# A change to a kernel

A Trainium2 kernel in Tile. Each change is traced through the code before it is run; then its result is given, and at the end why.

## The inputs

From the reference program:

~~~python
D_MODEL = 1024
BATCH = 1
SEQ = 1024
DEPTH = 1
HD = 64
QBLK = 128
A_GROUPS = 3
A_HEADS = 8
A_PATTERNS = ((128, 1), (512, 4), (2048, 16))
A_QKV_W = A_GROUPS * A_HEADS * HD
BRANCH_W = A_HEADS * HD
B_HEADS = 8
B_KV = 2
NSA_CMP_BLK = 32
NSA_CMP_STRIDE = 16
NSA_CMP_HIDDEN = 256
NSA_SEL_BLK = 64
NSA_N_SEL = 16
NSA_WINDOW = 512
C_HEADS = 8
C_KV = 2
C_WINDOW = 128
N_BRANCH = 3
DEEPNORM_ALPHA = (2 * DEPTH) ** 0.25
DEEPNORM_BETA = (8 * DEPTH) ** -0.25
LN_EPS = 1e-5
NEG = -1e30
FORCE_SCORE = 1e4
ATTN_SCALE = HD ** -0.5
IN_WIDTHS = (A_QKV_W, A_QKV_W, A_QKV_W, BRANCH_W,
             B_HEADS * HD, B_KV * HD, B_KV * HD, B_KV * HD, B_KV * HD, B_KV * HD, B_KV * HD,
             BRANCH_W, B_HEADS * 3,
             C_HEADS * HD, C_KV * HD, C_KV * HD, BRANCH_W,
             N_BRANCH * D_MODEL)
IN_COLS = sum(IN_WIDTHS)
kernel_name = "hybrid_dilated_nsa_swa_gated_deepnorm"
_drawn_inputs = setup_inputs
def setup_inputs(seed: int = 0) -> dict:
    key = jax.random.key(seed)
    ks = jax.random.split(key, 11)
    x = jax.random.normal(ks[0], (BATCH, SEQ, D_MODEL), jnp.float32)
    w_in = jax.random.normal(ks[1], (DEPTH, D_MODEL, IN_COLS), jnp.float32) * D_MODEL ** -0.5
    b_in = 0.02 * jax.random.normal(ks[2], (DEPTH, IN_COLS), jnp.float32)
    w_cmp1 = jax.random.normal(ks[3], (DEPTH, 2, NSA_CMP_BLK * HD, NSA_CMP_HIDDEN), jnp.float32) * (NSA_CMP_BLK * HD) ** -0.5
    w_cmp2 = jax.random.normal(ks[4], (DEPTH, 2, NSA_CMP_HIDDEN, HD), jnp.float32) * NSA_CMP_HIDDEN ** -0.5
    cmp_pos = 0.02 * jax.random.normal(ks[5], (DEPTH, 2, NSA_CMP_BLK, HD), jnp.float32)
    sinks = 0.5 * jax.random.normal(ks[6], (DEPTH, C_HEADS), jnp.float32)
    w_branch = jax.random.normal(ks[7], (DEPTH, N_BRANCH, BRANCH_W, D_MODEL), jnp.float32) * (BRANCH_W ** -0.5 * DEEPNORM_BETA)
    w_out = jax.random.normal(ks[8], (DEPTH, D_MODEL, D_MODEL), jnp.float32) * (D_MODEL ** -0.5 * DEEPNORM_BETA)
    ln_g = 1.0 + 0.02 * jax.random.normal(ks[9], (DEPTH, D_MODEL), jnp.float32)
    ln_b = 0.02 * jax.random.normal(ks[10], (DEPTH, D_MODEL), jnp.float32)
    return {"x": x, "w_in": w_in, "b_in": b_in, "w_cmp1": w_cmp1, "w_cmp2": w_cmp2,
            "cmp_pos": cmp_pos, "sinks": sinks, "w_branch": w_branch, "w_out": w_out,
            "ln_g": ln_g, "ln_b": ln_b}
def setup_inputs(seed=0):
    import zlib
    import numpy as np
    out = dict(_drawn_inputs(seed))
    spreads = {}
    factors = {'b_in': 8.0, 'cmp_pos': 64.0, 'sinks': 23.617, 'ln_g': 8.107, 'ln_b': 8.315}
    for name, (base, spread) in spreads.items():
        noise = np.random.default_rng([zlib.crc32(name.encode()), seed]).standard_normal(out[name].shape)
        drawn = base * np.exp(spread * noise) if base else spread * noise
        out[name] = __import__('jax').numpy.asarray(drawn.astype(out[name].dtype))
    for name, factor in factors.items():
        out[name] = (out[name] * factor).astype(out[name].dtype)
    return out
~~~

## The kernel

This version passes the check below. Parts that the changes do not touch are left out, as marked.

~~~python
from contextlib import ExitStack
import numpy as np
import concourse.bass as bass
import concourse.tile as tile
from concourse import mybir
from concourse._compat import with_exitstack
F32 = mybir.dt.float32
F32R = mybir.dt.float32r
AF = mybir.ActivationFunctionType
OP = mybir.AluOpType
PSUM = bass.MemoryType.PSUM
P = 128
S = 1024
D = 1024
KT = 8
NB = 8
BIG = 1.0e30
# ... lines 18 to 20 left out
SEL_W, CMP_W = 1024, 120
TILES = {}
# ... lines 23 to 31 left out
    TILES[_x] = _n
# ... lines 33 to 35 left out
        TILES[_x, _p] = _n
# ... lines 37 to 41 left out
NT = _n
# ... lines 43 to 46 left out
    at = dict(zip(names, np.concatenate([[0], np.cumsum(w)[:-1]])))
    cols = np.zeros((NT, P), np.int64)
    i = np.arange(P)
    for key, n in TILES.items():
        if isinstance(key, str):
            cols[n] = at[key] + i
        elif key[0] in ("aq", "ak", "av"):
# ... lines 54 to 61 left out
def _constants():
# ... lines 63 to 66 left out
    sel = np.where(d >= 0, d, BIG).astype(f)
    v = np.arange(P)[None, :]
    far = np.where(v > p, p + 512 - v, BIG).astype(f)
    u = np.arange(CMP_W)[None, :]
    d = p - 16 * (u - 56) - 31
    cmp_ = np.where(d >= 0, d, BIG).astype(f)
    i, r = p % 32, p // 32
    v = np.arange(256)[None, :]
    d = i + 224 - v
    g1 = np.where((d >= 0) & (d <= 128), 4 * d, BIG).astype(f)
    g2 = np.where((d >= 0) & (d <= 512) & (d % 4 == 0), 4 * d, BIG).astype(f)
    d = 4 * i + r + 128 - v
    g0 = np.where((d >= 0) & (d <= 128), d, BIG).astype(f)
    d = p + 128 - v
# ... lines 81 to 88 stand in the diff
B_STRIP = SEL_W + P + CMP_W
TAP = None
# ... lines 91 to 94 left out
def trunk(ctx: ExitStack, tc: tile.TileContext, xt, x, w, wg, bt, bg, w1, w2, pos, sinks, wbr, wout,
          lng, lnb, const, out):
    nc = tc.nc
# ... lines 98 to 199 stand in the diff
            st = ap.tile([P, B_STRIP], F32, tag="strip", name=f"ast{p}{s}")
# ... lines 201 to 207 stand in the diff
        (q0, k0, v0), (q1, k1, v1), (q2, k2, v2) = t[0], t[1], t[2]
        v1, v2 = [v.rearrange("p (r c) d -> p r c d", r=4) for v in (v1, v2)]
# ... lines 210 to 216 stand in the diff
                wid = 32 * (b + 1)
                n0 = 256 if b else 128
                npad = nch * P
# ... lines 220 to 236 stand in the diff
                                     k0[hs, (b + 1) * P - n0:(b + 1) * P], start=True, stop=True)
                    e2 = e[:, :2 * npad].rearrange("p (g c) -> p g c", g=2)
                    if wid < npad:
                        nc.gpsimd.memset(e2[:, :, wid:], BIG)
                    st = strips[s]
                    st2 = st[:, :512].rearrange("p (g c) -> p g c", g=2)
# ... lines 243 to 247 left out
                    nc.vector.tensor_tensor_reduce(
                        e[:, 2 * npad:tot], ps0[:, s, :n0], st[:, 768 - n0:768], 1.0, mn[:, s:s + 1],
                        OP.add, OP.min, mn[:, s:s + 1])
                    nc.scalar.activation(e, e, AF.Exp, bias=mn[:, s:s + 1], scale=-1.0,
# ... lines 252 to 254 left out
                pt0 = []
                for s in range(2):
# ... lines 257 to 264 stand in the diff
                        nc.tensor.transpose(tq[:, j], e[:, (n1 + j) * P:(n1 + j + 1) * P], ident)
                    evac_copy(pts[s][:, bl], tp[:, :n1])
                    z = ap.tile([P, 2, P], F32, tag="pt0", name="apt0", bufs=3)
                    pt0.append(z)
                    evac_copy(z[:, :n0 // P], tq[:, :n0 // P])
# ... lines 270 to 275 left out
            for r in range(4):
                for i, v in enumerate((v1, v2)):
                    for c in range(nch):
                        for s in range(2):
                            nc.tensor.matmul(
                                pvn[64 * s:64 * s + 64, r], v[:, r, c, 64 * s:64 * s + 64],
                                pts[s][:, :, i * nch + c, 32 * r:32 * r + 32], start=False,
                                stop=(r == 3 and i == 1 and c == nch - 1), skip_group_check=True)
            nc.vector.tensor_copy(
                y[:, gb * 512:(gb + 1) * 512].rearrange("p (b i r) -> p b r i", b=4, r=4),
                pvn.rearrange("p r b i -> p b r i"))
# ... lines 287 to 347 stand in the diff
            for j in range(4):
                pp = 4 * c + j
                st = ap.tile([P, 2, 63], F32, tag="cst", name="cst")
                nc.vector.tensor_scalar(
                    st, k2[:, :, pp:pp + 8 * 62 + 1:8], pt[:, pp:pp + 1], None, op0=OP.add)
                nc.tensor.matmul(ph, st.rearrange("p a b -> p (a b)"), wc[:, j], start=(pp == 0), stop=(pp == 15))
        x1 = ap.tile([126, 256], F32, tag="tmp", name="cx", bufs=3)
        nc.scalar.copy(x1, ph)
        x2 = ap.tile([126, 256], F32, tag="tmp", name="cx2", bufs=3)
        nc.vector.tensor_mul(x2, x1, x1)
        nc.vector.tensor_scalar(x2, x2, 0.044715, 1.0, op0=OP.mult, op1=OP.add)
        nc.vector.tensor_mul(x2, x2, x1)
# ... lines 360 to 366 stand in the diff
        nc.vector.tensor_copy(hT, tp)
        wt = ap.tile([P, 2, 64], F32, tag="cw2", name="cw2")
        load(wt, w2[which])
# ... lines 370 to 376 stand in the diff
                                 start=(c == 0), stop=(c == 1), skip_group_check=True)
        t = ap.tile([P, 64], F32, tag="kc", name="kct", bufs=4)
        nc.vector.memset(t, 0.0)
# ... lines 380 to 390 stand in the diff
                                 start=(c == 0 and s == 0), stop=(c == 1), skip_group_check=True)
# ... lines 392 to 425 stand in the diff
        for b in range(NB):
            nsel = (b + 1) * P
            near = min(b + 1, 4) * P
            far = P if b >= 4 else 0
            tot = near + far + 64
            pts = []
            for s in range(2):
                st = strips[s]
# ... lines 434 to 437 left out
                mn = ap.tile([P, 3], F32, tag="mn", name="bmn", bufs=4)
                den = ap.tile([P, 3], F32, tag="den", name="bden", bufs=4)
# ... lines 440 to 455 stand in the diff
                                                   OP.add, OP.min, mn[:, 1:2])
                scores(ps[:, P:P + 64], qs, kc, s, b, slice(0, 64))
                co = 1152 + 56 - 8 * b
                nc.vector.tensor_tensor_reduce(e2[:, near + far:], ps[:, P:P + 64], st[:, co:co + 64], 1.0, INIT,
                                               OP.add, OP.min, mn[:, 2:3])
                parts = ((e2[:, near + far:], 2, 0), (e1[:, :], 0, 1), (e2[:, :near + far], 1, 2))
# ... lines 462 to 465 left out
                nc.vector.tensor_mul(rc, rc, gts[:, b, 3 * h:3 * h + 3])
                for e, i, g in parts:
                    nc.vector.tensor_scalar(e, e, rc[:, g:g + 1], None, op0=OP.mult)
                units = [(e1, j, P) for j in range(b + 1)] + [(e2, j, P) for j in range((near + far) // P)]
                units += [(e2, (near + far) // P, 64)]
# ... lines 471 to 477 stand in the diff
                    if nf:
                        evac_copy(pt[:, u0:u0 + nf], tp[:, :nf])
                    if nf < len(us):
# ... lines 481 to 487 stand in the diff
            for j, v in enumerate(vs):
                for s in range(2):
                    nc.tensor.matmul(pv[64 * s:64 * s + 64, b % 4], v[:, 64 * s:64 * s + 64], pts[s][:, j],
                                     start=(j == 0), stop=False, skip_group_check=True)
            for s in range(2):
                nc.tensor.matmul(pv[64 * s:64 * s + 64, b % 4], vc[:, s], pts[s][:63, len(vs)],
                                 start=False, stop=True, skip_group_check=True)
            if b % 4 == 3:
                nc.vector.tensor_copy(y[:, (b - 3) * P:(b + 1) * P], pv.rearrange("p a b -> p (a b)"))
        tap(f"yb{p}", y)
        store_y(("b", p), y)
    def c_attention(p, qs, ks, v):
# ... lines 500 to 506 stand in the diff
            n = 256 if b else 128
# ... lines 508 to 514 stand in the diff
                e = ap.tile([P, 257], F32, tag="e", name="ce", bufs=3)
                rows.append(e)
                scores(ps[:, s, :n], qs, ks, s, b, slice((b + 1) * P - n, (b + 1) * P))
                nc.vector.tensor_tensor_reduce(e[:, :n], ps[:, s, :n], strips[s][:, 256 - n:256], 1.0,
                                               nsink[:, h:h + 1], OP.add, OP.min, mn[:, s:s + 1])
                nc.vector.tensor_copy(e[:, n:n + 1], nsink[:, h:h + 1])
                nc.scalar.activation(e[:, :n + 1], e[:, :n + 1], AF.Exp, bias=mn[:, s:s + 1], scale=-1.0,
# ... lines 522 to 528 stand in the diff
                for j in range(nk):
                    nc.tensor.transpose(tp[:, s, j], e[:, j * P:(j + 1) * P], ident)
# ... lines 531 to 537 stand in the diff
                                     pt[:, s, j], start=(j == 0), stop=(j == nk - 1), skip_group_check=True)
            if b % 4 == 3:
# ... lines 540 to 606 stand in the diff
                if ib == 2:
                    nc.scalar.copy(mhl[d][0][:, c], mm[:, c])
                    nc.gpsimd.tensor_sub(mhl[d][1][:, c], mm[:, c], mhl[d][0][:, c].bitcast(F32))
# ... lines 610 to 619 stand in the diff
    gb = gslot("lng")
    load(gb, lng.to_broadcast([P, D]))
    bb = gslot("lnb")
    load(bb, lnb.to_broadcast([P, D]))
    for b in range(NB):
        c = slice(b * P, (b + 1) * P)
        xr = gslot(f"xres{b}")
        load(xr, x[c, :])
# ... lines 628 to 634 stand in the diff
                nc.tensor.matmul(ps, mh[:, c], lo[:, ch], start=False, stop=False)
                nc.tensor.matmul(ps, ml[:, c], hi[:, ch], start=False, stop=(k == KT - 1))
            nc.vector.scalar_tensor_tensor(xr[:, ch], xr[:, ch], ALPHA, ps, op0=OP.mult, op1=OP.add,
                                           accum_out=sm[:, h:h + 1])
        mu = ep.tile([P, 4], F32, tag="mu", name="mu")
        nc.vector.tensor_add(mu[:, 0:1], sm[:, 0:1], sm[:, 1:2])
        nc.vector.tensor_scalar(mu[:, 1:2], mu[:, 0:1], -1.0 / D, None, op0=OP.mult)
        sq = gslot(f"sq{b}")
        nc.scalar.activation(sq, xr, AF.Square, bias=mu[:, 1:2], scale=1.0, accum_out=mu[:, 2:3])
        v_ = ep.tile([P, 4], F32, tag="vv", name="vv")
# ... lines 645 to 664 left out
def layout(inputs):
    g = {k: np.asarray(v) for k, v in inputs.items()}
    x = np.ascontiguousarray(g["x"][0])
    cols, gate = _columns()
    w_in, b_in = g["w_in"][0], g["b_in"][0]
    perm = np.concatenate([np.where(np.arange(P) < 64, 64 * p + np.arange(P), 64 * (p + 3) + np.arange(P))
                           for p in range(4)])
    wbr = np.stack([g["w_branch"][0, 0], g["w_branch"][0, 1][perm], g["w_branch"][0, 2][perm]])
    a = {
# ... lines 674 to 682 stand in the diff
        "sinks": g["sinks"].reshape(1, 8),
        "wbr": np.ascontiguousarray(wbr.reshape(3, 4, P, 8, P).transpose(0, 3, 2, 1, 4)).reshape(3, 8, P, 512),
        "wout": np.ascontiguousarray(g["w_out"][0].reshape(KT, P, D)),
        "lng": g["ln_g"].reshape(1, D),
        "lnb": g["ln_b"].reshape(1, D),
        "const": _constants(),
# ... lines 689 to 696 left out
~~~

## The check

Each version is built for the chip and then run in the instruction-level simulator with its race detector on. The run must end, and the outputs must be finite and agree with the reference within bounds. A version can fail by a data race, a semaphore race, a deadlock, NaN or inf, wrong values, a read of memory that it has not written, or a refusal by the build. The simulator fills memory that was never written with NaN and refuses most reads of bytes that still belong to an earlier tile. Tile gives a tile its slot at its first write; tiles of one tag take their slots in the order in which the code first writes them, while other ready work may be reordered; a deadlock over slots is found when the kernel is built.

## Change 1, to the kernel above

~~~diff
--- before.py
+++ after.py
@@ -81,8 +81,9 @@
     c = np.where((d >= 0) & (d <= 127), d, BIG).astype(f)
     ident = np.eye(P, dtype=f)
     rows = (p >= 31).astype(f)
-    return np.concatenate([ident, rows, sel, far, cmp_, g1, g2, g0, c], axis=1)
-C_ID, C_ROW, C_SEL = 0, 128, 129
+    summ = ((np.arange(P)[:, None] % 32) == np.arange(24)[None, :]).astype(f)
+    return np.concatenate([ident, rows, summ, sel, far, cmp_, g1, g2, g0, c], axis=1)
+C_ID, C_ROW, C_SUM, C_SEL = 0, 128, 129, 153
 C_A = C_SEL + SEL_W + P + CMP_W
 C_C = C_A + 768
 C_ALL = C_C + 256
@@ -98,102 +99,205 @@
     a_slope = [float(2.0 ** (-8.0 * (i + 1) / 24)) for i in range(24)]
     b_slope = [float(2.0 ** -(i + 1)) for i in range(8)]
     cpool = ctx.enter_context(tc.tile_pool(name="cpool", bufs=1))
-    wpool = ctx.enter_context(tc.tile_pool(name="wpool", bufs=2))
-    psum = ctx.enter_context(tc.tile_pool(name="psum", bufs=2, space=PSUM))
+    psum = ctx.enter_context(tc.tile_pool(name="psum", bufs=8, space=PSUM))
     dram = ctx.enter_context(tc.tile_pool(name="dram", bufs=1, space=bass.MemoryType.DRAM))
-    con = cpool.tile([P, C_ALL], F32, name="con")
-    ident = con[:, C_ID:C_ID + P]
+    ident = cpool.tile([P, P], F32, name="ident")
     btile = cpool.tile([P, NT], F32, name="btile")
-    btq = cpool.tile([P, NT], F32, name="btq")
-    bth = cpool.tile([P, NT], F32, name="bth")
-    xh = [cpool.tile([P, S], F32R, tag=f"xh{k}", name=f"xh{k}") for k in range(KT)]
-    xl = [cpool.tile([P, S], F32R, tag=f"xl{k}", name=f"xl{k}") for k in range(KT)]
     sink = cpool.tile([P, 8], F32, name="sink")
     nsink = cpool.tile([P, 8], F32, name="nsink")
+    gts = cpool.tile([P, 8, 24], F32, name="gts")
+    rowm = cpool.tile([P, 1], F32, name="rowm")
     ydram = {}
-    engs = [nc.sync]
-    def load(dst, src, e=0):
-        engs[e % len(engs)].dma_start(out=dst, in_=src)
-    def load_x(k):
-        raw = wpool.tile([P, S], F32, tag="raw", name=f"xr{k}", bufs=3)
-        load(raw, xt[k])
-        nc.scalar.copy(xh[k], raw)
-        nc.vector.tensor_sub(xl[k], raw, xh[k].bitcast(F32))
-    def weights(src, n, name, q=1024):
-        raw = wpool.tile([P, q], F32, tag="raw", name=f"wr_{name}", bufs=3)
-        hi = wpool.tile([P, q], F32R, tag="whi", name=f"wh_{name}")
-        lo = wpool.tile([P, q], F32R, tag="wlo", name=f"wl_{name}")
-        load(raw, src)
-        nc.scalar.copy(hi, raw)
-        nc.gpsimd.tensor_sub(lo, raw, hi.bitcast(F32))
-        return hi, lo
-    def product(ps, hi, lo, mh, ml, m=P, nk=KT):
-        for k in range(nk):
-            h, l = hi[:, k * m:(k + 1) * m], lo[:, k * m:(k + 1) * m]
-            nc.tensor.matmul(ps, h, mh[k], start=(k == 0), stop=False)
-            nc.tensor.matmul(ps, h, ml[k], start=False, stop=False)
-            nc.tensor.matmul(ps, l, mh[k], start=False, stop=(k == nk - 1))
-    def halves(ts, h):
-        return [t[:, h * 512:(h + 1) * 512] for t in ts]
-    def dense(key, evac):
-        n = TILES[key]
-        hi, lo = weights(w[n], n, f"d{n}")
-        for h in range(2):
-            ps = psum.tile([P, 512], F32, tag="dn", name=f"dn{n}_{h}")
-            product(ps, hi, lo, halves(xh, h), halves(xl, h))
-            evac(h, ps)
-        return n
-    def scaled(o, ps, n, eng=None):
-        nc.scalar.activation(o, ps, AF.Identity, bias=btq[:, n:n + 1], scale=-0.125)
-    def biased(o, ps, n):
-        nc.scalar.activation(o, ps, AF.Identity, bias=btile[:, n:n + 1], scale=1.0)
+    hdram = {}
+    def load(dst, src):
+        nc.sync.dma_start(out=dst, in_=src)
+    def store(dst, src):
+        nc.sync.dma_start(out=dst, in_=src)
     cnt = {"ev": 0}
     def evac_copy(o, i):
         cnt["ev"] += 1
-        if cnt["ev"] % 2:
+        if cnt["ev"] % 3:
             nc.scalar.copy(o, i)
         else:
             nc.vector.tensor_copy(o, i)
-    att = tc.tile_pool(name="att", bufs=2)
-    ap = att.__enter__()
-    def slot(name, dt=F32, shape=(P, 1024)):
-        return ap.tile(list(shape), dt, tag="g", name=name, bufs=11)
+    def mm3(ps, hi, lo, mh, ml, first, last):
+        n = len(mh)
+        for k in range(n):
+            h, l = hi[:, k * P:(k + 1) * P], lo[:, k * P:(k + 1) * P]
+            nc.tensor.matmul(ps, h, mh[k], start=(first and k == 0), stop=False, skip_group_check=True)
+            nc.tensor.matmul(ps, h, ml[k], start=False, stop=False, skip_group_check=True)
+            nc.tensor.matmul(ps, l, mh[k], start=False, stop=(last and k == n - 1), skip_group_check=True)
+    XOPS = ("b11", "b21", "t2", "t1", "b22", "t3", "t4")
+    dpool = tc.tile_pool(name="dpool", bufs=2)
+    dp = dpool.__enter__()
+    xh = {o: [dp.tile([P, 512], F32R, name=f"xh_{o}{j}", bufs=1) for j in range(4)] for o in XOPS}
+    xl = {o: [dp.tile([P, 512], F32R, name=f"xl_{o}{j}", bufs=1) for j in range(4)] for o in XOPS}
+    wgt = dp.tile([P, KT, 32], F32, tag="raw", name="wgt", bufs=2)
+    load(wgt, wg)
+    gsum = [psum.tile([P, 512], F32, tag="ps", name=f"gs{h}") for h in range(2)]
+    for j in range(4):
+        r1 = dp.tile([P, S], F32, tag="out", name=f"xr1{j}", bufs=4)
+        r2 = dp.tile([P, S], F32, tag="out", name=f"xr2{j}", bufs=4)
+        load(r1, xt[j])
+        load(r2, xt[4 + j])
+        for k, r in ((j, r1), (4 + j, r2)):
+            for h in range(2):
+                g = k % 4
+                nc.tensor.matmul(gsum[h][32 * g:32 * g + 32], wgt[:, k], r[:, h * 512:(h + 1) * 512],
+                                 start=(k < 4), stop=(k >= 4), skip_group_check=True, tile_position=(0, 32 * g))
+        v = {"b11": r1[:, :512], "b21": r2[:, :512], "b22": r2[:, 512:]}
+        b12 = r1[:, 512:]
+        for o in ("t1", "t2", "t3", "t4"):
+            v[o] = dp.tile([P, 512], F32, tag="st", name=f"x{o}{j}", bufs=4)
+        def xsplit(o, j=j, v=v):
+            nc.scalar.copy(xh[o][j], v[o])
+            nc.vector.tensor_sub(xl[o][j], v[o], xh[o][j].bitcast(F32))
+        xsplit("b11")
+        nc.gpsimd.tensor_sub(v["t1"], b12, v["b11"])
+        nc.gpsimd.tensor_sub(v["t2"], v["b22"], v["t1"])
+        xsplit("t2")
+        xsplit("t1")
+        xsplit("b21")
+        nc.gpsimd.tensor_sub(v["t3"], v["b22"], b12)
+        nc.gpsimd.tensor_sub(v["t4"], v["b21"], v["t2"])
+        xsplit("t3")
+        xsplit("b22")
+        xsplit("t4")
+    load(btile, bt)
+    def small_setup():
+        load(ident, const[:, C_ID:C_ID + P])
+        load(rowm, const[:, C_ROW:C_ROW + 1])
+        load(sink, sinks.to_broadcast([P, 8]))
+        nc.vector.tensor_scalar(nsink, sink, -1.0, None, op0=OP.mult)
+    def gates_b():
+        selm = dp.tile([P, 24], F32, tag="sel", name="selm", bufs=1)
+        load(selm, const[:, C_SUM:C_SUM + 24])
+        bgb = dp.tile([P, 24], F32, tag="sel2", name="bgb", bufs=1)
+        load(bgb, bg.to_broadcast([P, 24]))
+        gx = dp.tile([P, S], F32, tag="out", name="gx", bufs=4)
+        for h in range(2):
+            nc.scalar.copy(gx[:, h * 512:(h + 1) * 512], gsum[h])
+        gp = psum.tile([P, 8, 24], F32, tag="ps", name="gp")
+        for b in range(8):
+            nc.tensor.matmul(gp[:, b], gx[:, b * P:(b + 1) * P], selm, start=(b == 0), stop=(b == 7),
+                             skip_group_check=True)
+        nc.vector.tensor_tensor(gts, gp, bgb[:, None, :].to_broadcast([P, 8, 24]), op=OP.add)
+        nc.scalar.activation(gts, gts, AF.Tanh, scale=0.5)
+        nc.vector.tensor_scalar(gts, gts, 0.5, 0.5, op0=OP.mult, op1=OP.add)
+        nc.vector.tensor_scalar(gts[:, 0, 0:24:3], gts[:, 0, 0:24:3], rowm, None, op0=OP.mult)
+    def dense_pair(k1, k2):
+        n1, n2 = TILES[k1], TILES[k2]
+        raw = dp.tile([P, 2, 1024], F32, tag="raw", name=f"w{n1}", bufs=2)
+        load(raw[:, 0], w[n1])
+        load(raw[:, 1], w[n2])
+        if k1[0] in ("aq", "bq", "cq"):
+            nc.vector.tensor_scalar(raw, raw, -0.125, None, op0=OP.mult)
+            b1, b2 = btq[:, n1:n1 + 1], btq[:, n2:n2 + 1]
+        else:
+            b1, b2 = btile[:, n1:n1 + 1], btile[:, n2:n2 + 1]
+        v = {"a11": raw[:, 0, :512], "a12": raw[:, 0, 512:], "a22": raw[:, 1, 512:]}
+        a21 = raw[:, 1, :512]
+        for o in ("s1", "s2", "s3", "s4"):
+            v[o] = dp.tile([P, 512], F32, tag="st", name=f"{o}_{n1}", bufs=4)
+        hi, lo = {}, {}
+        def split(o):
+            hi[o] = dp.tile([P, 512], F32R, tag="wop", name=f"h{o}_{n1}", bufs=20)
+            lo[o] = dp.tile([P, 512], F32R, tag="wop", name=f"l{o}_{n1}", bufs=20)
+            nc.scalar.copy(hi[o], v[o])
+            nc.gpsimd.tensor_sub(lo[o], v[o], hi[o].bitcast(F32))
+        split("a11")
+        nc.vector.tensor_add(v["s1"], a21, v["a22"])
+        nc.vector.tensor_sub(v["s2"], v["s1"], v["a11"])
+        nc.vector.tensor_sub(v["s3"], v["a11"], a21)
+        nc.vector.tensor_sub(v["s4"], v["a12"], v["s2"])
+        for o in ("s2", "s1", "a12", "s3", "s4", "a22"):
+            split(o)
+        ps = [psum.tile([P, 512], F32, tag="ps", name=f"dn{n1}_{i}") for i in range(5)]
+        tm = {o: dp.tile([P, 512], F32, tag="tm", name=f"{o}{n1}", bufs=6) for o in ("c1", "c2", "c5", "c3")}
+        def prod(i, a, b, first, last):
+            mm3(ps[i], hi[a], lo[a], xh[b], xl[b], first, last)
+        o1 = dp.tile([P, S], F32, tag="out", name=f"o{n1}", bufs=4)
+        o2 = dp.tile([P, S], F32, tag="out", name=f"o{n2}", bufs=4)
+        def half(o, h, key, src):
+            if folded(key):
+                return (o.rearrange("p (r c) -> p c r", r=4)[:, h * 128:(h + 1) * 128],
+                        src.rearrange("p (c r) -> p c r", r=4))
+            return o[:, h * 512:(h + 1) * 512], src
+        prod(0, "a11", "b11", True, True)
+        nc.scalar.copy(tm["c1"], ps[0])
+        prod(1, "s2", "t2", True, True)
+        nc.vector.tensor_add(tm["c2"], ps[1], tm["c1"])
+        prod(2, "s1", "t1", True, True)
+        nc.scalar.activation(tm["c5"], ps[2], AF.Identity, bias=b2, scale=1.0)
+        prod(0, "a12", "b21", False, True)
+        d, e = half(o1, 0, k1, ps[0])
+        nc.scalar.activation(d, e, AF.Identity, bias=b1, scale=1.0)
+        prod(3, "s3", "t3", True, True)
+        nc.vector.tensor_add(tm["c3"], ps[3], tm["c2"])
+        d, e = half(o2, 1, k2, tm["c3"])
+        nc.gpsimd.tensor_add(d, e, half(o2, 1, k2, tm["c5"])[1])
+        prod(2, "s4", "b22", False, True)
+        d, e = half(o1, 1, k1, ps[2])
+        nc.vector.scalar_tensor_tensor(d, e, b1, half(o1, 1, k1, tm["c2"])[1], op0=OP.add, op1=OP.add)
+        prod(4, "a22", "t4", True, True)
+        d, e = half(o2, 0, k2, ps[4])
+        nc.vector.scalar_tensor_tensor(d, e, b2, half(o2, 0, k2, tm["c3"])[1], op0=OP.add, op1=OP.add)
+        for k, o in ((k1, o1), (k2, o2)):
+            if k[0] == "av" or k in ("bsv", "bwv", "cv"):
+                v_ = dp.tile([P, 8, P], F32, tag="out", name="vt", bufs=4)
+                to_tokens(o, v_)
+                o = v_.rearrange("p a b -> p (a b)")
+            elif k[0] == "aq" and k[2] == 0:
+                q_ = dp.tile([P, S], F32, tag="out", name="qt", bufs=4)
+                for h in range(2):
+                    c = slice(512 * h, 512 * h + 512)
+                    nc.scalar.copy(q_[:, c].rearrange("p (b r i) -> p b r i", b=4, r=4),
+                                   o[:, c].rearrange("p (b i r) -> p b r i", b=4, r=4))
+                o = q_
+            hdram[k] = dram.tile([P, S], F32, name=f"h{TILES[k]}")
+            store(hdram[k], o)
+    def folded(key):
+        return key[0] in ("aq", "ak", "av") and key[2] > 0
     def to_tokens(vt, v):
         for h in range(2):
-            tp = psum.tile([P, 4, P], F32, tag="tr", name="tv")
+            tp = psum.tile([P, 4, P], F32, tag="ps", name="tv")
             for j in range(4):
                 nc.tensor.transpose(tp[:, j], vt[:, (4 * h + j) * P:(4 * h + j + 1) * P], ident)
             evac_copy(v[:, 4 * h:4 * h + 4], tp)
+    btq = cpool.tile([P, NT], F32, name="btq")
+    nc.vector.tensor_scalar(btq, btile, -0.125, None, op0=OP.mult)
+    pairs = [(("cq", 0), ("cq", 1)), (("cq", 2), ("cq", 3)), ("ck", "cv")]
+    for p in (0, 2):
+        for g in range(3):
+            pairs += [((t, p, g), (t, p + 1, g)) for t in ("aq", "ak", "av")]
+    pairs += [("bck", "bcv"), ("bsk", "bwk"), ("bsv", "bwv"), (("bq", 0), ("bq", 1)), (("bq", 2), ("bq", 3))]
+    for br in "abc":
+        pairs += [((br + "g", p), (br + "g", p + 1)) for p in (0, 2)]
+    for b in range(3):
+        pairs += [(("mg", b, d), ("mg", b, d + 1)) for d in range(0, 8, 2)]
+    for i, (k1, k2) in enumerate(reversed(pairs)):
+        dense_pair(k1, k2)
+        if i == 0:
+            small_setup()
+        if i == 1:
+            gates_b()
+    dpool.__exit__(None, None, None)
+    att = tc.tile_pool(name="att", bufs=2)
+    ap = att.__enter__()
+    con = ap.tile([P, C_ALL - C_SEL], F32, name="con", bufs=1)
+    load(con, const[:, C_SEL:])
+    def slot(name, dt=F32, shape=(P, 1024)):
+        return ap.tile(list(shape), dt, tag="g", name=name, bufs=26)
+    def fetch(key, name, shape=(P, 1024)):
+        t = slot(name, shape=shape)
+        load(t if len(shape) == 2 else t.rearrange("p a b -> p (a b)"), hdram[key])
+        return t
     def store_y(key, y):
         ydram[key] = dram.tile([P, S], F32, name="y_%s%d" % key)
-        nc.sync.dma_start(out=ydram[key], in_=y)
-    def a_dense(p):
-        t = {}
-        for g in range(3):
-            q = slot(f"aq{p}{g}")
-            k = slot(f"ak{p}{g}")
-            n = TILES["aq", p, g]
-            def evq(h, ps, q=q, n=n):
-                scaled(q[:, h * 512:(h + 1) * 512].rearrange("p (b r i) -> p b r i", b=4, r=4),
-                       ps.rearrange("p (b i r) -> p b r i", b=4, r=4), n)
-            dense(("aq", p, g), evq)
-            n = TILES["ak", p, g]
-            def evk(h, ps, k=k, n=n, g=g):
-                if g == 0:
-                    biased(k[:, h * 512:(h + 1) * 512], ps, n)
-                else:
-                    biased(k.rearrange("p (r c) -> p r c", r=4)[:, :, h * 128:(h + 1) * 128],
-                           ps.rearrange("p (c r) -> p r c", r=4), n)
-            dense(("ak", p, g), evk)
-            vt = slot(f"avt{p}{g}")
-            n = TILES["av", p, g]
-            def evv(h, ps, k=vt, n=n, g=g):
-                evk(h, ps, k, n, g)
-            dense(("av", p, g), evv)
-            v = slot(f"av{p}{g}", shape=(P, 8, P))
-            to_tokens(vt, v)
-            t[g] = (q, k, v)
-        return t
+        store(ydram[key], y)
+    def a_load(p):
+        return {g: (fetch(("aq", p, g), f"aq{p}{g}"), fetch(("ak", p, g), f"ak{p}{g}"),
+                    fetch(("av", p, g), f"av{p}{g}", (P, 8, P))) for g in range(3)}
     def a_attention(p, t):
         strips = []
         for s in range(2):
@@ -201,7 +305,7 @@
             h = 2 * p + s
             for i, g in enumerate((1, 2, 0)):
                 nc.vector.tensor_scalar(st[:, 256 * i:256 * i + 256],
-                                        con[:, C_A + 256 * i:C_A + 256 * i + 256],
+                                        con[:, C_A - C_SEL + 256 * i:C_A - C_SEL + 256 * i + 256],
                                         a_slope[8 * g + h], None, op0=OP.mult)
             strips.append(st)
         y = slot(f"ya{p}")
@@ -210,7 +314,7 @@
         for gb in range(2):
             nch = gb + 1
             pts = [ap.tile([P, 4, 2 * nch, P], F32, tag="pt", name=f"apt{p}{gb}{s}", bufs=3) for s in range(2)]
-            pv = psum.tile([P, 4, P], F32, tag="pv", name=f"apv{p}{gb}", bufs=1)
+            pv = psum.tile([P, 4, P], F32, tag="ps", name=f"apv{p}{gb}")
             pvn = pv.rearrange("p r (b i) -> p r b i", b=4)
             for bl in range(4):
                 b = 4 * gb + bl
@@ -220,17 +324,17 @@
                 tot = 2 * npad + n0
                 mn = ap.tile([P, 2], F32, tag="mn", name="amn", bufs=4)
                 den = ap.tile([P, 2], F32, tag="den", name="aden", bufs=4)
-                ps0 = psum.tile([P, 2, 256], F32, tag="s", name="as0", bufs=3)
+                ps0 = psum.tile([P, 2, 256], F32, tag="ps", name="as0")
                 rows = []
                 for s in range(2):
                     hs = slice(64 * s, 64 * s + 64)
                     e = ap.tile([P, tot], F32, tag="e", name="ae", bufs=3)
                     rows.append(e)
-                    ps = psum.tile([P, 2, 256], F32, tag="s", name="as1", bufs=3)
+                    ps = psum.tile([P, 2, 256], F32, tag="ps", name="as1")
                     for i, (q, k) in enumerate(((q1, k1), (q2, k2))):
                         for r in range(4):
                             nc.tensor.matmul(ps[32 * r:32 * r + 32, i, :wid],
-                                             q[hs, b * P + 32 * r:b * P + 32 * r + 32],
+                                             q[hs, 256 * r + 32 * b:256 * r + 32 * b + 32],
                                              k[hs, 256 * r:256 * r + wid], start=True, stop=True,
                                              tile_position=(64 * s, 32 * r))
                     nc.tensor.matmul(ps0[:, s, :n0], q0[hs, b * P:(b + 1) * P],
@@ -257,8 +361,8 @@
                     e = rows[s]
                     nc.vector.tensor_scalar(e, e, rc[:, s:s + 1], None, op0=OP.mult)
                     n1 = 2 * nch
-                    tp = psum.tile([P, 4, P], F32, tag="tr", name="atp")
-                    tq = psum.tile([P, 2, P], F32, tag="tr", name="atq") if nch == 2 else tp[:, 2:4]
+                    tp = psum.tile([P, 4, P], F32, tag="ps", name="atp")
+                    tq = psum.tile([P, 2, P], F32, tag="ps", name="atq") if nch == 2 else tp[:, 2:4]
                     for j in range(n1):
                         nc.tensor.transpose(tp[:, j], e[:, j * P:(j + 1) * P], ident)
                     for j in range(n0 // P):
@@ -287,61 +391,40 @@
         tap(f"ya{p}", y)
         store_y(("a", p), y)
     def qstack(key, name):
-        n = TILES[key]
+        t = fetch(key, name)
         qs = [slot(f"{name}{s}", F32R) for s in range(2)]
-        def ev(h, ps):
-            t = ap.tile([P, 512], F32, tag="tmp", name="qt", bufs=3)
-            scaled(t, ps, n)
-            c = slice(h * 512, (h + 1) * 512)
-            for s in range(2):
-                a, b = slice(64 * s, 64 * s + 64), slice(64 - 64 * s, 128 - 64 * s)
-                nc.vector.tensor_copy(qs[s][a, c], t[a])
-                nc.vector.tensor_sub(qs[s][b, c], t[a], qs[s][a, c].bitcast(F32))
-        dense(key, ev)
-        return qs
-    def split_k(t, ks, kl, c):
         for s in range(2):
             a, b = slice(64 * s, 64 * s + 64), slice(64 - 64 * s, 128 - 64 * s)
-            nc.vector.tensor_copy(ks[s][a, c], t[a])
-            nc.scalar.copy(ks[s][b, c], t[a])
-            nc.vector.tensor_sub(kl[a, c], t[a], ks[s][a, c].bitcast(F32))
+            nc.scalar.copy(qs[s][a], t[a])
+            nc.gpsimd.tensor_sub(qs[s][b], t[a], qs[s][a].bitcast(F32))
+        return qs
+    def split_k(t, ks, kl):
+        for s in range(2):
+            a, b = slice(64 * s, 64 * s + 64), slice(64 - 64 * s, 128 - 64 * s)
+            nc.vector.tensor_copy(ks[s][a], t[a])
+            nc.scalar.copy(ks[s][b], t[a])
+            nc.gpsimd.tensor_sub(kl[a], t[a], ks[s][a].bitcast(F32))
     def kstack(key):
-        n = TILES[key]
+        t = fetch(key, key)
         ks = [slot(f"{key}{s}", F32R) for s in range(2)]
         kl = slot(f"{key}l", F32R)
-        def ev(h, ps):
-            t = ap.tile([P, 512], F32, tag="tmp", name="kt", bufs=3)
-            biased(t, ps, n)
-            split_k(t, ks, kl, slice(h * 512, (h + 1) * 512))
-        dense(key, ev)
+        split_k(t, ks, kl)
         return ks, kl
-    def vtokens(key):
-        n = TILES[key]
-        vt = slot(f"{key}t")
-        dense(key, lambda h, ps: biased(vt[:, h * 512:(h + 1) * 512], ps, n))
-        v = slot(key, shape=(P, 8, P))
-        to_tokens(vt, v)
-        return v
     def scores(ps, qs, ks, s, b, cols):
         kk, kl = ks
         hs = slice(64 * s, 64 * s + 64)
         nc.tensor.matmul(ps, qs[s][:, b * P:(b + 1) * P], kk[s][:, cols], start=True, stop=False)
         nc.tensor.matmul(ps, qs[s][hs, b * P:(b + 1) * P], kl[hs, cols], start=False, stop=True)
     def b_compress(which):
-        key = ("bck", "bcv")[which]
-        n = TILES[key]
+        kt = fetch(("bck", "bcv")[which], f"kt{which}")
         k2 = slot(f"k2{which}", shape=(P, 2, 512))
         pt = ap.tile([P, 16], F32, tag="pos", name=f"pos{which}")
         load(pt, pos[which])
-        def ev(h, ps):
-            p2 = ps.rearrange("p (m o) -> p o m", o=2)
+        for s in range(2):
             for o in range(2):
-                for s in range(2):
-                    a = slice(64 * s, 64 * s + 64)
-                    nc.scalar.activation(k2[64 * o:64 * o + 64, s, 256 * h:256 * h + 256], p2[a, o],
-                                         AF.Identity, bias=btile[a, n:n + 1], scale=1.0)
-        dense(key, ev)
-        ph = psum.tile([126, 256], F32, tag="s", name=f"ph{which}", bufs=3)
+                (nc.scalar.copy if o else nc.vector.tensor_copy)(
+                    k2[64 * o:64 * o + 64, s], kt[64 * s:64 * s + 64, o::2])
+        ph = psum.tile([126, 256], F32, tag="ps", name=f"ph{which}")
         for c in range(4):
             wc = slot(f"w1_{which}{c}", shape=(P, 4, 256))
             load(wc, w1[which, c])
@@ -360,7 +443,7 @@
         th = ap.tile([126, 256], F32, tag="tmp", name="cth", bufs=3)
         nc.scalar.activation(th, x2, AF.Tanh, scale=float(np.sqrt(2.0 / np.pi)))
         nc.vector.scalar_tensor_tensor(x1, th, 1.0, x1, op0=OP.add, op1=OP.mult)
-        tp = psum.tile([P, 2, 126], F32, tag="tr", name="ctp")
+        tp = psum.tile([P, 2, 126], F32, tag="ps", name="ctp")
         for c in range(2):
             nc.tensor.transpose(tp[:, c], x1[:, c * P:(c + 1) * P], ident[:126, :126])
         hT = ap.tile([P, 2, 126], F32, tag="cst", name="chT")
@@ -370,7 +453,7 @@
         return hT, wt
     def b_kcmp():
         hT, wt = b_compress(0)
-        po = psum.tile([P, 64], F32, tag="s", name="pkc", bufs=3)
+        po = psum.tile([P, 64], F32, tag="ps", name="pkc")
         for s in range(2):
             for c in range(2):
                 nc.tensor.matmul(po[64 * s:64 * s + 64, :63], wt[:, c], hT[:, c, 63 * s:63 * s + 63],
@@ -380,11 +463,11 @@
         nc.vector.tensor_scalar(t[:, :63], po[:, :63], 0.5, None, op0=OP.mult)
         ks = [ap.tile([P, 64], F32R, tag="kc", name=f"kc{s}", bufs=4) for s in range(2)]
         kl = ap.tile([P, 64], F32R, tag="kc", name="kcl", bufs=4)
-        split_k(t, ks, kl, slice(0, 64))
+        split_k(t, ks, kl)
         return ks, kl
     def b_vcmp():
         hT, wt = b_compress(1)
-        po = psum.tile([63, 2, 64], F32, tag="s", name="pvc", bufs=3)
+        po = psum.tile([63, 2, 64], F32, tag="ps", name="pvc")
         for s in range(2):
             for c in range(2):
                 nc.tensor.matmul(po[:, s], hT[:, c, 63 * s:63 * s + 63], wt[:, c],
@@ -392,34 +475,11 @@
         v = ap.tile([63, 2, 64], F32, tag="vc", name="vc", bufs=1)
         nc.vector.tensor_scalar(v, po, 0.5, None, op0=OP.mult)
         return v
-    def b_gates():
-        raw = wpool.tile([P, 192], F32, tag="raw", name="wr_g", bufs=3)
-        hi = wpool.tile([P, 192], F32R, tag="whi", name="wh_g")
-        lo = wpool.tile([P, 192], F32R, tag="wlo", name="wl_g")
-        load(raw, wg)
-        nc.scalar.copy(hi, raw)
-        nc.gpsimd.tensor_sub(lo, raw, hi.bitcast(F32))
-        bgt = ap.tile([24, 1], F32, tag="bgt", name="bgt", bufs=1)
-        load(bgt, bg)
-        bgh = ap.tile([24, 1], F32, tag="bgh", name="bgh", bufs=1)
-        nc.vector.tensor_scalar(bgh, bgt, 0.5, None, op0=OP.mult)
-        th = slot("gth", shape=(24, 1024))
-        for h in range(2):
-            ps = psum.tile([24, 512], F32, tag="dn", name="dng")
-            product(ps, hi, lo, halves(xh, h), halves(xl, h), m=24)
-            nc.scalar.activation(th[:, h * 512:(h + 1) * 512], ps, AF.Tanh, bias=bgh, scale=0.5)
-        tp = psum.tile([P, 8, 24], F32, tag="tr", name="gtp")
-        for b in range(8):
-            nc.tensor.transpose(tp[:, b], th[:, b * P:(b + 1) * P], ident[:24, :24])
-        g = ap.tile([P, 8, 24], F32, tag="gts", name="gts", bufs=1)
-        nc.vector.tensor_scalar(g, tp, 0.5, 0.5, op0=OP.mult, op1=OP.add)
-        nc.vector.tensor_scalar(g[:, 0, 0:24:3], g[:, 0, 0:24:3], con[:, C_ROW:C_ROW + 1], None, op0=OP.mult)
-        return g
     def b_attention(p, qs, kse, kwi, kc, vse, vwi, vc, gts):
         strips = []
         for s in range(2):
             st = ap.tile([P, B_STRIP], F32, tag="strip", name=f"bst{p}{s}")
-            nc.vector.tensor_scalar(st, con[:, C_SEL:C_SEL + B_STRIP], b_slope[p + 4 * s], None, op0=OP.mult)
+            nc.vector.tensor_scalar(st, con[:, 0:B_STRIP], b_slope[p + 4 * s], None, op0=OP.mult)
             strips.append(st)
         y = slot(f"yb{p}")
         pv = None
@@ -440,16 +500,16 @@
                 init = INIT
                 for c in range(0, nsel, 512):
                     n = min(512, nsel - c)
-                    ps = psum.tile([P, 512], F32, tag="s", name="bs1", bufs=3)
+                    ps = psum.tile([P, 512], F32, tag="ps", name="bs1")
                     scores(ps[:, :n], qs, kse, s, b, slice(c, c + n))
                     nc.vector.tensor_tensor_reduce(e1[:, c:c + n], ps[:, :n], st[:, so + c:so + c + n], 1.0, init,
                                                    OP.add, OP.min, mn[:, 0:1])
                     init = mn[:, 0:1]
-                ps = psum.tile([P, 512], F32, tag="s", name="bs2", bufs=3)
+                ps = psum.tile([P, 512], F32, tag="ps", name="bs2")
                 scores(ps[:, :near], qs, kwi, s, b, slice((b + 1) * P - near, (b + 1) * P))
                 nc.vector.tensor_tensor_reduce(e2[:, :near], ps[:, :near], st[:, 1024 - near:1024], 1.0, INIT,
                                                OP.add, OP.min, mn[:, 1:2])
-                ps = psum.tile([P, 512], F32, tag="s", name="bs3", bufs=3)
+                ps = psum.tile([P, 512], F32, tag="ps", name="bs3")
                 if far:
                     scores(ps[:, :P], qs, kwi, s, b, slice((b - 4) * P, (b - 3) * P))
                     nc.vector.tensor_tensor_reduce(e2[:, near:near + P], ps[:, :P], st[:, 1024:1152], 1.0, mn[:, 1:2],
@@ -471,7 +531,7 @@
                 pt = ap.tile([P, 16, P], F32, tag="pt", name="bpt", bufs=3)
                 for u0 in range(0, len(units), 4):
                     us = units[u0:u0 + 4]
-                    tp = psum.tile([P, 4, P], F32, tag="tr", name="btp")
+                    tp = psum.tile([P, 4, P], F32, tag="ps", name="btp")
                     for j, (e, k, n) in enumerate(us):
                         nc.tensor.transpose(tp[:n, j], e[:, k * P:k * P + n], ident)
                     nf = sum(n == P for _, _, n in us)
@@ -481,7 +541,7 @@
                         evac_copy(pt[:64, u0 + nf], tp[:64, nf])
                 pts.append(pt)
             if b % 4 == 0:
-                pv = psum.tile([P, 4, P], F32, tag="pv", name="bpv", bufs=1)
+                pv = psum.tile([P, 4, P], F32, tag="ps", name="bpv")
             vs = [vse[:, j] for j in range(b + 1)]
             vs += [vwi[:, b + 1 - near // P + j] for j in range(near // P)]
             vs += [vwi[:, b - 4]] if far else []
@@ -500,7 +560,7 @@
         strips = []
         for s in range(2):
             st = ap.tile([P, B_STRIP], F32, tag="strip", name=f"cst{p}{s}")
-            nc.vector.tensor_scalar(st[:, :256], con[:, C_C:C_C + 256], b_slope[p + 4 * s], None, op0=OP.mult)
+            nc.vector.tensor_scalar(st[:, :256], con[:, C_C - C_SEL:C_C - C_SEL + 256], b_slope[p + 4 * s], None, op0=OP.mult)
             strips.append(st)
         y = slot(f"yc{p}")
         for b in range(NB):
@@ -508,7 +568,7 @@
             nk = n // P
             den = ap.tile([P, 2], F32, tag="den", name="cden", bufs=4)
             mn = ap.tile([P, 2], F32, tag="mn", name="cmn", bufs=4)
-            ps = psum.tile([P, 2, 256], F32, tag="s", name="cs", bufs=3)
+            ps = psum.tile([P, 2, 256], F32, tag="ps", name="cs")
             rows = []
             for s in range(2):
                 h = p + 4 * s
@@ -522,7 +582,7 @@
                                      accum_out=den[:, s:s + 1])
             rc = ap.tile([P, 2], F32, tag="rc", name="crc", bufs=4)
             nc.vector.reciprocal(rc, den)
-            tp = psum.tile([P, 2, 2, P], F32, tag="tr", name="ctp")
+            tp = psum.tile([P, 2, 2, P], F32, tag="ps", name="ctp")
             for s in range(2):
                 e = rows[s]
                 nc.vector.tensor_scalar(e[:, :n], e[:, :n], rc[:, s:s + 1], None, op0=OP.mult)
@@ -531,7 +591,7 @@
             pt = ap.tile([P, 2, 2, P], F32, tag="pt", name="cpt", bufs=3)
             evac_copy(pt[:, :, :nk], tp[:, :, :nk])
             if b % 4 == 0:
-                pv = psum.tile([P, 4, P], F32, tag="pv", name="cpv", bufs=1)
+                pv = psum.tile([P, 4, P], F32, tag="ps", name="cpv")
             for j in range(nk):
                 for s in range(2):
                     nc.tensor.matmul(pv[64 * s:64 * s + 64, b % 4], v[:, b + 1 - nk + j, 64 * s:64 * s + 64],
@@ -540,67 +600,55 @@
                 nc.vector.tensor_copy(y[:, (b - 3) * P:(b + 1) * P], pv.rearrange("p a b -> p (a b)"))
         tap(f"yc{p}", y)
         store_y(("c", p), y)
-    load(btile, bt)
-    nc.vector.tensor_scalar(btq, btile, -0.125, None, op0=OP.mult)
-    nc.vector.tensor_scalar(bth, btile, 0.5, None, op0=OP.mult)
-    for k in range(KT):
-        load_x(k)
-    load(con, const)
-    load(sink, sinks.to_broadcast([P, 8]))
-    nc.vector.tensor_scalar(nsink, sink, -1.0, None, op0=OP.mult)
-    ks = kstack("ck")
-    v = vtokens("cv")
+    ks, v = kstack("ck"), fetch("cv", "cv", (P, 8, P))
     for p in range(4):
         c_attention(p, qstack(("cq", p), f"cq{p}"), ks, v)
     for p in range(4):
-        a_attention(p, a_dense(p))
+        a_attention(p, a_load(p))
     kc, vc = b_kcmp(), b_vcmp()
-    gts = b_gates()
     kse, kwi = kstack("bsk"), kstack("bwk")
-    vse, vwi = vtokens("bsv"), vtokens("bwv")
+    vse, vwi = fetch("bsv", "bsv", (P, 8, P)), fetch("bwv", "bwv", (P, 8, P))
     for p in range(4):
         b_attention(p, qstack(("bq", p), f"bq{p}"), kse, kwi, kc, vse, vwi, vc, gts)
     att.__exit__(None, None, None)
     ep = ctx.enter_context(tc.tile_pool(name="ep", bufs=2))
-    def gslot(name, dt=F32):
-        return ep.tile([P, S], dt, tag="g", name=name, bufs=24)
+    def gslot(name, dt=F32, bufs=30):
+        return ep.tile([P, S], dt, tag="g", name=name, bufs=bufs)
     merged = [None] * 8
     mhl = [None] * 8
     for ib, br in enumerate("cab"):
         bi = "abc".index(br)
         yh, yl = [], []
         for p in range(4):
-            yr = gslot(f"yr{br}{p}")
+            yr, gr = gslot(f"yr{br}{p}"), gslot(f"gr{br}{p}")
             load(yr, ydram[br, p])
-            n = TILES[br + "g", p]
+            load(gr, hdram[br + "g", p])
             h_, l_ = gslot(f"yh{br}{p}", F32R), gslot(f"yl{br}{p}", F32R)
             yh.append(h_)
             yl.append(l_)
-            def ev(h, ps, yr=yr, n=n, h_=h_, l_=l_):
-                c = slice(h * 512, (h + 1) * 512)
-                t = ep.tile([P, 512], F32, tag="t", name="gt", bufs=4)
-                nc.scalar.activation(t, ps, AF.Tanh, bias=bth[:, n:n + 1], scale=0.5)
-                nc.vector.scalar_tensor_tensor(t, t, 1.0, yr[:, c], op0=OP.add, op1=OP.mult)
-                u = ep.tile([P, 512], F32, tag="t", name="gu", bufs=4)
-                nc.vector.scalar_tensor_tensor(u, ps, btile[:, n:n + 1], t, op0=OP.add, op1=OP.mult)
-                nc.vector.tensor_scalar(t, u, 0.25, None, op0=OP.mult)
-                nc.vector.tensor_copy(h_[:, c], t)
-                nc.gpsimd.tensor_sub(l_[:, c], t, h_[:, c].bitcast(F32))
-            dense((br + "g", p), ev)
+            t = gslot(f"gt{br}{p}")
+            nc.scalar.activation(t, gr, AF.Tanh, scale=0.5)
+            nc.vector.scalar_tensor_tensor(t, t, 1.0, yr, op0=OP.add, op1=OP.mult)
+            nc.vector.scalar_tensor_tensor(t, t, 0.25, gr, op0=OP.mult, op1=OP.mult)
+            nc.scalar.copy(h_, t)
+            nc.gpsimd.tensor_sub(l_, t, h_.bitcast(F32))
         for d in range(8):
-            n = TILES["mg", bi, d]
             th = gslot(f"th{br}{d}")
-            def ev(h, ps, th=th, n=n):
-                nc.scalar.activation(th[:, h * 512:(h + 1) * 512], ps, AF.Tanh, bias=bth[:, n:n + 1], scale=0.5)
-            dense(("mg", bi, d), ev)
-            hi, lo = weights(wbr[bi, d], 0, f"b{bi}{d}", q=512)
+            load(th, hdram["mg", bi, d])
+            nc.scalar.activation(th, th, AF.Tanh, scale=0.5)
+            raw = ep.tile([P, 512], F32, tag="wr", name=f"wr{br}{d}", bufs=3)
+            hi = ep.tile([P, 512], F32R, tag="wh", name=f"wh{br}{d}", bufs=2)
+            lo = ep.tile([P, 512], F32R, tag="wl", name=f"wl{br}{d}", bufs=2)
+            load(raw, wbr[bi, d])
+            nc.scalar.copy(hi, raw)
+            nc.gpsimd.tensor_sub(lo, raw, hi.bitcast(F32))
             mm = gslot(f"m{br}{d}")
             if ib == 2:
                 mhl[d] = gslot(f"mh{d}", F32R), gslot(f"ml{d}", F32R)
             for h in range(2):
                 c = slice(h * 512, (h + 1) * 512)
-                ps = psum.tile([P, 512], F32, tag="dn", name="dbr")
-                product(ps, hi, lo, halves(yh, h), halves(yl, h), nk=4)
+                ps = psum.tile([P, 512], F32, tag="ps", name="dbr")
+                mm3(ps, hi, lo, [t[:, c] for t in yh], [t[:, c] for t in yl], True, True)
                 nc.vector.scalar_tensor_tensor(mm[:, c], th[:, c], 1.0, ps, op0=OP.add, op1=OP.mult)
                 if ib:
                     nc.gpsimd.tensor_add(mm[:, c], mm[:, c], merged[d][:, c])
@@ -610,10 +658,9 @@
             merged[d] = mm
     wo = []
     for k in range(KT):
-        raw = wpool.tile([P, S], F32, tag="raw", name=f"wor{k}", bufs=3)
+        raw = gslot(f"wor{k}")
         load(raw, wout[k])
-        hi = cpool.tile([P, S], F32R, tag=f"xh{k}", name=f"woh{k}")
-        lo = cpool.tile([P, S], F32R, tag=f"xl{k}", name=f"wol{k}")
+        hi, lo = gslot(f"woh{k}", F32R), gslot(f"wol{k}", F32R)
         nc.scalar.copy(hi, raw)
         nc.vector.tensor_sub(lo, raw, hi.bitcast(F32))
         wo.append((hi, lo))
@@ -628,7 +675,7 @@
         sm = ep.tile([P, 4], F32, tag="sm", name="sm")
         for h in range(2):
             ch = slice(h * 512, (h + 1) * 512)
-            ps = psum.tile([P, 512], F32, tag="dn", name="do")
+            ps = psum.tile([P, 512], F32, tag="ps", name="do")
             for k in range(KT):
                 (mh, ml), (hi, lo) = mhl[k], wo[k]
                 nc.tensor.matmul(ps, mh[:, c], hi[:, ch], start=(k == 0), stop=False)
@@ -674,9 +721,9 @@
         "xt": np.ascontiguousarray(x.T).reshape(KT, P, S),
         "x": x,
         "w": np.ascontiguousarray(w_in[:, cols].reshape(KT, P, NT, P).transpose(2, 1, 0, 3)).reshape(NT, P, KT * P),
-        "wg": np.ascontiguousarray(w_in[:, gate].reshape(KT, P, 24).transpose(1, 0, 2)).reshape(P, KT * 24),
+        "wg": np.pad(w_in[:, gate].reshape(KT, P, 24).transpose(1, 0, 2), ((0, 0), (0, 0), (0, 8))),
         "bt": np.ascontiguousarray(b_in[cols].T),
-        "bg": b_in[gate].reshape(24, 1),
+        "bg": b_in[gate].reshape(1, 24),
         "w1": np.ascontiguousarray(g["w_cmp1"][0].reshape(2, 4, 4, P, 256).transpose(0, 1, 3, 2, 4)),
         "w2": np.ascontiguousarray(g["w_cmp2"][0].reshape(2, 2, P, 64).transpose(0, 2, 1, 3)),
         "pos": np.ascontiguousarray(g["cmp_pos"][0].reshape(2, 16, P).transpose(0, 2, 1)),
~~~

### Trace

1. The hunks, in order.
- Constants: `summ` [128,24] is inserted and C_SEL becomes 153.
- Setup: `wpool` goes; PSUM becomes one tag "ps" with 8 banks. `dpool` holds split x operands, gate sums `gsum`, and weight tags "raw", "wop", "st", "tm", "out". `dense_pair` makes two tiles with seven half products and stores them in `hdram`.
- `ap` opens later: `con` starts at C_SEL, "g" has 26 slots, and `fetch` reads `hdram`.
- `a_attention`: strip offsets, q index `256 * r + 32 * b`, PSUM tags.
- `qstack`, `split_k`, `kstack`, `b_compress`: full-width, some subtractions on GpSimd.
- `b_gates` removed; `b_attention` and `c_attention` change offsets and PSUM tags.
- Tail: `ep` tag "g" goes from 24 to 30 slots; gates come from `hdram`; `woh`/`wol` move from `cpool` to `gslot`.
- `layout`: `wg` padded to [128,8,32], `bg` [1,24].

2. Constants. Ident is columns 0..127, rows 128, summ 129..152, sel from 153. `con` loads `const[:, C_SEL:]`, 1024+128+120+768+256 = 2296 columns, which equals C_ALL - C_SEL. The strips read from 0, C_A - C_SEL and C_C - C_SEL. These offsets agree.

3. Gate sums. k=0 writes quadrant 0 with start, and k=4 adds there; k=3 and k=7 use quadrant 3. The Trainium skill's PSUM page says a start clears bits per bank and quadrant, so quadrants do not disturb each other. The padding makes each write 32 rows, so `gx` copies only written rows. `selm` sums rows p%32. `gp` starts only at b=0; the other columns find clear bits and overwrite. Gate values are right.

4. Are the seven products right? T1=B12-B11, T2=B22-T1, T3=B22-B12, T4=B21-T2; S1=A21+A22, S2=S1-A11, S3=A11-A21, S4=A12-S2. c1=A11B11, c2=c1+S2T2, c3=c2+S3T3. C11=c1+A12B21. C12=c2+S1T1+S4B22. C21=c3+A22T4, whose sign fits the reversed T4. C22=c3+c5. Each output gets its bias once: c5 carries b2, and `ps[2]` itself stays unbiased. `prod(0, "a12", "b21", False, True)` adds to bits left set by the first product, after the tracked copy to c1. Correct.

5. Folded order: o[256r+c] holds token 4c+r, and the new q slice 256r+32b+i gives token 128b+4i+r, the old one. For g=0 the `q_` copy makes the (b r i) order. In `b_compress`, `kt[..., o::2]` gives token 2m+o, as before. These match.

6. `dpool` space in bytes: x operands 56×2048=114688; raw 16384; out 16384; st 8192; wop 40960; tm 12288; sel pair 192; together 209088. `cpool`: ident 512, btile and btq 352 each (NT=88), sink and nsink 64, gts 768, rowm 4, padded to 32: 2080. The total is 211168 against about 212,800. It fits.

7. Slots in `dpool`. `gsum` holds 2 banks until `gates_b`; the pair uses 5, total 7 of 8, and slots come from a free pool. "wop" is written a11, s2, s1, a12, s3, s4, a22 and is consumed in the same order, 14 of 20. "out" needs at most o1, o2 and two `vt`, 4 of 4, with o1 freed after its transposes. `ident` is loaded after pair 0, an "mg" pair that does not transpose. Each of these drains.

8. `qstack`: `nc.gpsimd.tensor_sub(qs[s][b], t[a], ...)` at s=0 reads partitions 0..63 and writes 64..127. The GPSIMD page describes each core as working on its native 16 partitions; the Trainium skill does not say whether a shifted output is refused. Left as a risk. Both inputs share a start partition.

9. Attention "g", 26 slots: part A needs 9 fetched tiles plus y; part B keeps 6 k tiles, 2 v tiles, then t, two qs and y. Ample.

10. Tail "g", 30 slots, branches. At ib=2, d=7: yh/yl 8, mhl 14 earlier plus 2, old merged 1, th, mm, which is 27. It fits.

11. Tail "g", output weights. After the branches, `mhl` holds `gslot(f"mh{d}", F32R), gslot(f"ml{d}", F32R)` for 8 d: 16 slots. Each k now takes `raw = gslot(...)` and `hi, lo = gslot(f"woh{k}", F32R), gslot(f"wol{k}", F32R)`. Before, hi/lo reused `xh{k}`/`xl{k}` in `cpool`, outside this tag. Trips: k=0 holds 16+3, then 18 once raw is freed. k=3 peaks at 16+6+3=25 and leaves 24. k=5 peaks at 16+10+3=29 and leaves 28. k=6 has raw at 29, hi at 30, and lo needs slot 31.

12. Can reordering free a slot first? lo of k=6 reads raw 6 and hi 6, so neither is released. Each `mhl[k]` is read through `mh[:, c]` for c of b=0..7, and each `wo[k]` by all 16 (b,h) outputs. Matmuls for k up to 5 may run ahead, but only into 8 PSUM banks. A bank is freed after its output's k=7 product and the `scalar_tensor_tensor` that reads it, which needs wo[7]. So outputs nine to sixteen cannot begin, and they still read every mh, ml and earlier wo tile. Nothing in the 30 is released before k=6 and k=7 are written, and k=7 needs them all: 16+16=32, above 30 even without raw, `gb`, `bb` or `xr`.

13. Could the old 24 slots show this counting to be too strict? There at d=7, yh/yl 8, mhl 14, merged and th make 24; both d=7 products can go to two "dn" banks, freeing yh/yl before mm is written. Reordering explains that case. It has no counterpart in step 12, where 16 outputs meet 8 banks.

14. Weighing. The slot cycle in `ep` tag "g" is certain on every schedule and is found when the kernel is built, before any value is computed. The shifted GpSimd output is only a possible fault. The forecast is a deadlock over slots at the loading of `wol6`.

Verdict before the run: it deadlocks (chance of passing: 4 in 100).

### Result

The version deadlocked.

~~~text
DeadlockException: Deadlock detected!
Tile wol6_15120 (needed by I-15122, InstTensorTensor from kernel.py::665) is waiting for a slot of tag 'g' of pool 'ep' (bufs=30); all of that tag's slots are held by mh0_14723, mh1_14769, mh2_14815, mh3_14861, mh4_14907, mh5_14953, mh6_14999, mh7_15045, ml0_14724, ml1_14770, ml2_14816, ml3_14862, ml4_14908, ml5_14954, ml6_15000, ml7_15046, woh0_15083, woh1_15089, woh2_15095, woh3_15101, woh4_15107, woh5_15113, woh6_15119, wol0_15084, wol1_15090, wol2_15096, wol3_15102, wol4_15108, wol5_15114, wor6_15117.
Tile do_15424 (needed by I-15425, InstMatmult from kernel.py::681) is waiting for a slot of tag 'ps' of pool 'psum' (bufs=8); all of that tag's slots are held by do_15136, do_15162, do_15208, do_15234, do_15280, do_15306, do_15352, do_15378.
If the tiles on a line above must be live at the same time, raise bufs= for their tag or give some of them another tag.
  line 741, in kernel: nc = build(arrays)
  line 709, in build: with tile.TileContext(nc) as tc:
~~~

## Trying a fix

Steps 11 and 12 found this fault. The message's first line shows all 30 slots of tag g in ep held by 16 mh/ml tiles, 7 woh, 6 wol and wor6; its second shows eight do tiles holding ps. The repair must supply slots for the full 32 and the tail.

~~~diff
--- before.py
+++ after.py
@@ -613,5 +613,5 @@
     att.__exit__(None, None, None)
     ep = ctx.enter_context(tc.tile_pool(name="ep", bufs=2))
-    def gslot(name, dt=F32, bufs=30):
+    def gslot(name, dt=F32, bufs=40):
         return ep.tile([P, S], dt, tag="g", name=name, bufs=bufs)
     merged = [None] * 8
~~~

The 32 long-lived tiles leave 8 of 40 slots for wor, gb, bb, xr, sq and o, the margin that 24 slots gave beside 16 mh/ml tiles before. Space is 163840 for g, 14336 for wr, wh and wl, and 2080 for cpool: 180256 bytes plus small tiles, against about 212,800. The remaining risks are left-out tail lines and faults hidden until the run, such as the GpSimd subtraction into shifted partitions or a value beyond its bound; they look modest. Chance of passing: 86 in 100.

The patched version passed the check.

The run confirms that 40 slots let the build finish and that no second fault in the check lay behind the first; it was not run on a chip. The patch cures the fault: it adds no order and keeps the whole change, with `woh` and `wol` still in tag "g". It gives up 40960 bytes per partition, ten tiles of 4096.

## Why change 1 failed

The rule that decides the case is that Tile gives a tile its slot at its first write, as the check's text states. That the slot stays taken while reads are outstanding agrees with the holders in the message. Before the change, the `cpool` tags `xh{k}` and `xl{k}` kept the 16 output-weight tiles out of "g", and `raw` came from `wpool`.

On a chip. The build stops while the instructions are being ordered, so no program exists and nothing reaches a chip.

The trace in hindsight. Steps 11 and 12 decided it: the count up to a 31st slot for `wol6`, and eight banks that cannot drain without `wo[7]`. Step 1 misplaces the gate sums: `gsum` comes from `psum.tile(..., tag="ps")`, not from `dpool`. The slip does not touch the forecast, since step 7 counts them as two banks.

Step 8 left open whether the GpSimd subtraction with a shifted output would be refused. The patched version keeps `nc.gpsimd.tensor_sub(qs[s][b], t[a], ...)` and passed, so the build and the simulator accept it. Its pass also supports steps 2 to 5 on offsets, gate sums, the seven products and folded order, since those lines are unchanged in it, though no run tested them alone.

To carry over. When long-lived operands are moved from their own tags into a shared tag, count the tiles that must be live together at each first write of a tile of that tag, and check whether all the readers of one of them can finish before that write, given the slots and PSUM banks that they need themselves.
